# A change to a kernel

A Trainium2 kernel in raw Bass. Each change is traced through the code before it is run; then its result is given, and at the end why.

## The inputs

From the reference program:

~~~python
D_MODEL = 1024
BATCH = 1
SEQ = 256
DEPTH = 2
PLE_DIM = 256
N_EVEN = (DEPTH + 1) // 2
N_ODD = DEPTH // 2
DA_HEADS = 4
DA_HEAD_DIM = 64
DA_V_DIM = 2 * DA_HEAD_DIM
DA_QK_WIDTH = DA_HEADS * 2 * DA_HEAD_DIM
DA_WIDTH = DA_HEADS * DA_V_DIM
ROPE_THETA = 500000.0
ROT_DIM = DA_HEAD_DIM // 4
Q_BLOCK = 128
SC_WIDTH = 512
SC_WIDTH_CONV = 3
EVEN_IN_WIDTH = 3 * DA_QK_WIDTH // 2 * 2 // 2 * 0 + DA_QK_WIDTH * 2 + DA_WIDTH + 3 * SC_WIDTH
GM_WIDTH = D_MODEL
GM_GROUPS = 8
GM_GROUP_CH = GM_WIDTH // GM_GROUPS
GM_CHUNK = 128
D_FF = 2816
N_EXPERTS = 8
TOP_K = 2
MOE_BLOCK = 256
RMS_EPS = 1e-6
LN_EPS = 1e-5
HEAD_DIM = 64
D_MIX = D_MODEL
N_MIXERS = 4
N_GROUP_HEADS = D_MIX // (N_MIXERS * HEAD_DIM)
QB = 128
NEG = -1e30
TINY = 1e-30
BIG = 1e9
SWA_HEADS = N_GROUP_HEADS
SWA_KV_HEADS = 2
SWA_WINDOW = 128
MLA_HEADS = N_GROUP_HEADS
MLA_Q_RANK = 3 * D_MODEL // 16
MLA_KV_RANK = D_MODEL // 8
MLA_NOPE = 64
MLA_ROPE = 32
MLA_V = 64
ROPE_THETA_2 = 10000.0
NSA_CMP_LEN = 32
def setup_inputs(seed=0):
    out = dict(first_inputs(seed))
    for name, value in second_inputs(seed + 1).items():
        if name != "x":
            out[name + "_2"] = value
    return out
def setup_inputs(seed=0):
    import zlib
    import numpy as np
    out = dict(_drawn_inputs(seed))
    spreads = {}
    factors = {'ln_ple': 3.44,
     'c_ln_b': 4.944,
     'norm_mix_g_2': 8.0,
     'norm_mlp_g_2': 4.542,
     'b_ada_2': 2.674,
     'swa_sinks_2': 28.112,
     'mla_q_norm_g_2': 8.0,
     'mla_kv_norm_g_2': 8.0,
     'nsa_cmp_pos_k_2': 8.0,
     'nsa_cmp_pos_v_2': 31.15,
     'nsa_cmp_k_w1_2': 4.334,
     'nsa_cmp_k_w2_2': 4.198,
     'final_norm_g_2': 8.293}
    for name, (base, spread) in spreads.items():
        noise = np.random.default_rng([zlib.crc32(name.encode()), seed]).standard_normal(out[name].shape)
        drawn = base * np.exp(spread * noise) if base else spread * noise
        out[name] = jnp.asarray(drawn.astype(out[name].dtype))
    for name, factor in factors.items():
        out[name] = (out[name] * factor).astype(out[name].dtype)
    return out
~~~

## The kernel

This version passes the check below. Parts that the changes do not touch are left out, as marked.

~~~python
import math
from contextlib import ExitStack
import numpy as np
import concourse.bass as bass
from concourse import mybir
F32 = mybir.dt.float32
F32R = mybir.dt.float32r
I32 = mybir.dt.int32
U32 = mybir.dt.uint32
ALU = mybir.AluOpType
ACT = mybir.ActivationFunctionType
AX = mybir.AxisListType
P = 128
D = 1024
S = 256
KT = D // P
QB = S // P
BANK = 512
SLOT = 2048
# ... lines 20 to 25 stand in the diff
F2 = 4 * D
J2 = F2 // 256
# ... lines 28 to 44 left out
W_CIN = W_PLE0 + 5
W_COUT = W_CIN + 8
W_MOE = W_COUT + 4
W_PLE1 = W_MOE + 3 * J1 * NE
W_BLK = W_PLE1 + 5
B_ADA, B_IN, B_V, B_SMALL, B_CMP, B_OUT, B_MLP = 0, 24, 33, 35, 36, 38, 42
# ... lines 51 to 56 stand in the diff
               ("iota", 8), ("c", 8), ("bada", 64), ("mlag", 6), ("pos", 64), ("nsac", 2 * NCMP), ("ident", P),
               ("cmpw2", 2 * 192), ("before", P), ("slot", 2 * P), ("rot0", P), ("rotm", P), ("cosm", S), ("sinm", S),
# ... lines 59 to 75 left out
def build(nc, a, out):
    stream, consts, pos, lam_in, ln_rows, w_s, sinks, bada_rows, fin_row, x_in = (
        a[n] for n in ("stream", "consts", "pos", "lam", "ln_rows", "w_s", "sinks", "bada_rows", "fin_row", "x"))
    with ExitStack() as ctx:
        def sb(name, shape, dt=F32):
            return ctx.enter_context(nc.sbuf_tensor(name, shape, dt))
        def sem(name):
            return ctx.enter_context(nc.semaphore(name))
        ps = ctx.enter_context(nc.psum_tensor("ps", [P, 8, BANK], F32))
        ring = sb("ring", [P, RING, SLOT])
        w_hi = sb("w_hi", [P, PAIRS, HALF], F32R)
        w_lo = sb("w_lo", [P, PAIRS, HALF], F32R)
        x_hi = sb("x_hi", [P, KT, S], F32R)
        x_lo = sb("x_lo", [P, KT, S], F32R)
        h_hi = sb("h_hi", [P, 2, BANK], F32R)
        h_lo = sb("h_lo", [P, 2, BANK], F32R)
        resid = sb("resid", [P, QB, D])
        xT = sb("xT", [P, KT, S])
# ... lines 94 to 100 stand in the diff
        stat = sb("stat", [P, 16])
        neghalf = sb("neghalf", [P, 8])
        soft = sb("soft", [P, 4, 4, 4])
        csilu = sb("csilu", [P, KT])
# ... lines 105 to 119 left out
        place = sb("place", [P, QB, NE + 1])
        gate = sb("gate", [P, QB, NE + 1])
# ... lines 122 to 126 left out
        def col(name, a=0, n=None):
            lo, hi = COLS[name]
            return con[:, lo + a:(lo + a + n if n is not None else hi)]
        ident = col("ident")
# ... lines 131 to 140 left out
        selg = arena[:, 256:512].rearrange("p (b c) -> p b c", b=QB)
        selT = arena[:, 512:768].rearrange("p (b s) -> p b s", b=QB)
        y_rows = arena[:, 1024:2048]
        act_rows = arena[:, 2048:2560].rearrange("p (q n) -> p q n", q=2)
        hid_rows = arena[:, 2560:3072].rearrange("p (q n) -> p q n", q=2)
        zT = arena[:, 0:NT * S].rearrange("p (t s) -> p t s", s=S)
        v2 = arena[:, 4608:5632].rearrange("p (b n) -> p b n", b=QB)
# ... lines 148 to 165 stand in the diff
        hi_ready = sem("hi_ready")
        lo_ready = sem("lo_ready")
        half_done = sem("half_done")
# ... lines 169 to 182 left out
        normed_hi = sem("normed_hi")
        first_rows = sem("first_rows")
        squared = sem("squared")
        normed = sem("normed")
# ... lines 187 to 210 left out
        act_ready = sem("act_ready")
        hid_ready = sem("hid_ready")
# ... lines 213 to 223 left out
        class Pass:
            def __init__(self, name, chunk, landed, hi_ready, lo_ready, done, first_slot):
                self.chunk, self.landed, self.first = chunk, landed, first_slot
                self.hi_ready, self.lo_ready, self.done = hi_ready, lo_ready, done
                self.sel_ready = sem(name + "sel_ready")
                self.gather_ready = sem(name + "gather_ready")
                self.gathered = sem(name + "gathered")
                self.gathered_hi = sem(name + "gathered_hi")
                self.gathered_lo = sem(name + "gathered_lo")
                self.selT_ready = sem(name + "selT_ready")
                self.selT_kept = sem(name + "selT_kept")
                self.act_ready = sem(name + "act_ready")
                self.hid_ready = sem(name + "hid_ready")
                self.hidT_ready = sem(name + "hidT_ready")
                self.hidT_hi = sem(name + "hidT_hi")
                self.hidT_lo = sem(name + "hidT_lo")
                self.y_kept = sem(name + "y_kept")
                self.scattered = sem(name + "scattered")
                self.merged = sem(name + "merged")
        more_landed = [sem(f"more_landed{r}") for r in range(RING)]
        more_hi = sem("more_hi_ready")
        more_lo = sem("more_lo_ready")
# ... lines 246 to 261 left out
        gates_ready = sem("gates_ready")
# ... lines 263 to 273 stand in the diff
        def bc(ap, n):
            return ap.unsqueeze(2).broadcast_to([ap.shape[0], ap.shape[1], n])
        def rep(ap, n):
            return ap.unsqueeze(1).broadcast_to([ap.shape[0], n, ap.shape[1]])
        block = ctx.enter_context(nc.Block())
        @block.sync
        def _(sp):
            sp.dma_start(resid[:, :, :], x_in.rearrange("(b p) n -> p b n", p=P)).then_inc(resid_in, 16)
# ... lines 282 to 288 stand in the diff
                        sp.wait_ge(lo_ready, lap * (2 * RING) + 2 * (r + 1 - RING))
                        sp.dma_start(ring[:, r, :],
                                     stream[bass.ds(lap * RING + r, 1)].rearrange("a p n -> (a p) n"))\
                            .then_inc(landed[r], 16)
# ... lines 293 to 307 stand in the diff
                sp.dma_start(ring[:, n % RING, :], stream[n]).then_inc(landed[n % RING], 16)
            sp.wait_ge(resid_ready, 12)
            sp.dma_start(out.rearrange("(b p) n -> p b n", p=P), rows[:, :, :]).then_inc(out_done, 16)
            sp.wait_ge(out_done, 16)
        @block.tensor
# ... lines 313 to 319 stand in the diff
                return pe.matmul(out_, lhs[1], rhs[0], start=False, stop=stop)
            unsplit = [0]
            def rowsT(k):
                for n in range(4):
# ... lines 324 to 326 left out
                    for i in range(4):
# ... lines 328 to 335 stand in the diff
                    unsplit[0] = 0
            def feature_tile(m, b, i):
                w = half_slot(m, KT)
                for k in range(KT):
# ... lines 340 to 342 left out
                last.then_inc(half_done, 1)
# ... lines 344 to 349 left out
            def row_tile(m, lhs, b0, start, stop, blocks=QB, branch=False):
# ... lines 351 to 357 left out
                last.then_inc(half_done, 1)
# ... lines 359 to 363 left out
            def value_rows(n0):
                for k in range(KT):
# ... lines 366 to 370 left out
                    if k % 2:
                        last.then_inc(half_done, 1)
# ... lines 373 to 463 left out
            def up(n, banks, j, ready):
                if j >= 2:
                    pe.wait_ge(hid_ready, ready(j - 2))
                for s, b in enumerate(banks):
                    for i in range(2):
                        feature_tile(2 * (n + s) + i, b, i)
# ... lines 470 to 530 left out
            cat_transpose(8)
            pe.wait_ge(catT_kept, 6)
# ... lines 533 to 539 stand in the diff
                                     col("router", k * 8, 8), start=k == 0, stop=k == KT - 1)
            last.then_inc(logits_ready, 1)
            pe.wait_ge(member_ready, 1)
            pe.matmul(ps[:, 1, 0:8], col("before"), member[:, 0, :], start=True, stop=True)
            pe.matmul(ps[:, 1, 8:16], col("before"), member[:, 1, :], start=True, stop=False)
# ... lines 545 to 548 left out
            def gather(w, ready):
                pe.wait_ge(w.sel_ready, ready)
                for half_ in range(2):
                    for i in range(4):
                        f = 4 * half_ + i
                        for t in range(QB):
# ... lines 555 to 561 stand in the diff
                        expert(w, turn, x)
            def expert(w, turn_, x):
                def e(per, plus):
                    return turn_ * (2 * per) + (x * per + plus)
                pe.wait_ge(w.gathered_lo, e(2, 2))
# ... lines 567 to 578 stand in the diff
                    for i in range(2):
                        c = 256 * (j % 2) + i * P
                        last = pe.transpose(ps[:, 2, c:c + P], hid_rows[:, j % 2, i * P:(i + 1) * P], ident)
                    last.then_inc(w.hidT_ready, 1)
                def down(i, j):
                    pe.wait_ge(w.hidT_lo, e(J1, j + 1))
                    for kk in range(2):
# ... lines 586 to 590 left out
                        last.then_inc(w.done, 1)
                n = 0
                for j in range(J1 + 1):
                    if j < J1:
                        up(n, j % 2, 0)
                    if j == 1:
                        pe.wait_ge(w.merged, e(1, 1))
                    if j >= 1:
                        turn(j - 1)
                    if j == 2:
                        for t in range(QB):
# ... lines 602 to 608 stand in the diff
                        n += 1
                gather(w, e(1, 2))
                pe.wait_ge(w.selT_kept, e(1, 1))
                pe.wait_ge(w.y_kept, e(2, 2))
                for t in range(QB):
                    for h in range(2):
# ... lines 615 to 623 stand in the diff
                n0 = W_BLK + l * B_ALL
                pe.wait_ge(c_split, l + 1)
# ... lines 626 to 659 left out
                last.then_inc(half_done, 1)
# ... lines 661 to 670 left out
                for which in range(2):
# ... lines 672 to 678 left out
                    for h in range(2):
# ... lines 680 to 684 left out
                        last.then_inc(half_done, 1)
# ... lines 686 to 709 left out
        def _(dve):
            steps = [0]
            def link(ins):
# ... lines 713 to 728 stand in the diff
                return dve.tensor_tensor(lo, src, hi.bitcast(F32), ALU.subtract)
            roots = [0]
            def root(src, n, scale, eps):
                dve.tensor_scalar(stat[:, 0:n], src, scale, eps, ALU.mult, ALU.add).then_inc(root_asked, 1)
# ... lines 733 to 735 left out
            def norm_rows():
# ... lines 737 to 741 left out
                root(stat[:, 8:10], 2, 1.0 / D, RMS_EPS)
                for t in range(QB):
# ... lines 744 to 755 stand in the diff
                    h, t = b // 2, b % 2
                    dve.wait_ge(rowsT_ready, 4 * k + b + 1)
                    src = ps[:, 4 + b, :].rearrange("p (f s) -> p f s", f=4)
                    dst = xT[:, 4 * h:4 * h + 4, t * P:(t + 1) * P]
                    ins = dve.tensor_tensor(dst, src, bc(gain[:, 4 * h:4 * h + 4], P), ALU.mult)
                    if shift is not None:
# ... lines 762 to 770 stand in the diff
            def add_branch(end, gate=None):
                split_to(2 * end + PAIRS - 1)
                ahead[0] = 2 * end + PAIRS
                branches[0] += 1
                for t in range(QB):
                    if t == 0:
                        dve.wait_ge(first_rows, branches[0])
                    else:
                        dve.wait_ge(half_done, 2 * end)
# ... lines 780 to 878 left out
            def keep_cat(count, before, gain=None):
                for n in range(count):
# ... lines 881 to 884 left out
                    hi = x_hi[at].bitcast(F32)
# ... lines 886 to 994 left out
            def split_ple(layer):
                split(h_hi[:, 0, :], h_lo[:, 0, :], col("ple", 2 * S * layer, 2 * S)).then_inc(ple_split, 1)
# ... lines 997 to 1011 left out
            for t in range(QB):
# ... lines 1013 to 1015 left out
                dve.tensor_tensor(v_rows[:, t, :], v_rows[:, t, :], ln_b, ALU.add).then_inc(vn_ready, 1)
            for t in range(QB):
                for half in range(2):
                    dve.wait_ge(spatial_ready, 2 * t + half + 1)
                    for i in range(4):
                        g = 4 * half + i
                        ins = dve.scalar_tensor_tensor(out=rows[:, t, g * P:(g + 1) * P],
                                                       in0=ps[:, 2 * t + half, i * P:(i + 1) * P],
                                                       scalar=col("bs", g, 1), in1=u_rows[:, t, g * P:(g + 1) * P],
                                                       op0=ALU.add, op1=ALU.mult)
            ins.then_inc(heads_ready, 1)
# ... lines 1027 to 1033 stand in the diff
                link(dve.max(top[:, t, :], logit[:, t, :]))
                link(dve.max_index(topi[:, t, :], top[:, t, :], logit[:, t, :]))
                link(dve.tensor_copy(route[:, t, 0, :], topi[:, t, :]))
                ins = dve.tensor_tensor(route[:, t, 1, 0:1], top[:, t, 1:2], top[:, t, 0:1], ALU.subtract)
# ... lines 1038 to 1065 left out
            link(dve.tensor_scalar(member[:, :, :], member[:, :, :], -1000.0, 1000.0, ALU.mult, ALU.add))
            dve.tensor_tensor(place[:, :, 0:NE], place[:, :, 0:NE], member[:, :, :], ALU.add).then_inc(routed, 1)
# ... lines 1068 to 1080 stand in the diff
                                      ps[:, 6 + h, :].rearrange("p (f c) -> p f c", f=4),
                                      bc(gain(4)[:, 4 * h:4 * h + 4], P), ALU.mult).then_inc(w.gathered, 1)
# ... lines 1083 to 1091 stand in the diff
                with dve.Fori(0, NE // 2) as turn:
                    at = [0]
                    for x in range(2):
                        expert(w, turn, x, at)
            def expert(w, turn, x, at):
                def e(per, plus):
                    return turn * (2 * per) + (x * per + plus)
                def ahead(halves):
                    for m in range(at[0], min(x * EH + halves + PAIRS, BODY)):
                        dve.wait_ge(w.hi_ready, turn * BODY + (2 * w.first + m + 1))
                        a = m % 2 * HALF
                        dve.tensor_tensor(w_lo[:, m % PAIRS, :], ring[:, m // 2 % RING, a:a + HALF],
                                          w_hi[:, m % PAIRS, :].bitcast(F32), ALU.subtract).then_inc(w.lo_ready, 1)
                        at[0] = m + 1
                def lo(j):
                    dve.wait_ge(w.hidT_hi, e(J1, j + 1))
                    c = 256 * (j % 2)
                    dve.tensor_tensor(h_lo[:, j % 2, 0:256], ps[:, 2, c:c + 256], h_hi[:, j % 2, 0:256].bitcast(F32),
                                      ALU.subtract).then_inc(w.hidT_lo, 1)
                for j in range(J1):
# ... lines 1112 to 1115 left out
                    dve.wait_ge(w.act_ready, e(J1, j + 1))
                    dve.tensor_tensor(hid_rows[:, j % 2, :], act_rows[:, j % 2, :], ps[:, j % 2, 256:512], ALU.mult)\
                        .then_inc(w.hid_ready, 1)
                    if j == 3:
                        dve.wait_ge(w.selT_ready, e(1, 1))
# ... lines 1121 to 1124 left out
                take(w, [e(2, 3), e(2, 4)])
                for t in range(QB):
                    dve.wait_ge(w.scattered, e(2, t + 1))
# ... lines 1128 to 1137 stand in the diff
            split_ple(1)
            norm(5, gain(5))
            slots_done(W_PLE1 + 5)
# ... lines 1141 to 1150 left out
            for l in range(2):
                n0 = W_BLK + l * B_ALL
                for part in range(4):
                    slots_done(n0 + B_ADA + 4 * (part + 1))
                    for h in range(2):
# ... lines 1156 to 1161 left out
                        dve.tensor_reduce(ada[:, c:c + 4], ff[:, 2, :].rearrange("p (f s) -> p f s", f=4), AX.X,
                                          ALU.add).then_inc(ada_taken, 1)
# ... lines 1164 to 1242 left out
        def _(act):
            steps = [0]
            def link(ins):
# ... lines 1246 to 1263 stand in the diff
                if norms[0]:
                    act.wait_ge(resid_ready, norms[0])
                act.activation(rows[:, 1, :], resid[:, 1, :], ACT.Square, accum_out=stat[:, 9:10]).then_inc(squared, 1)
                norms[0] += 1
            def norm_hi(k):
                square_rows()
                for b in range(4):
                    h, t = b // 2, b % 2
                    act.wait_ge(gained, 4 * k + b + 1)
                    at = slice(None), slice(4 * h, 4 * h + 4), slice(t * P, (t + 1) * P)
                    act.activation(x_hi[at], xT[at], ACT.Copy).then_inc(normed_hi, 1)
# ... lines 1275 to 1283 left out
            act.activation(csilu[:, :], col("c"), ACT.Silu).then_inc(csilu_ready, 1)
            def keep_tiles(dst, count, n0, first=0):
                for s in range(first, count):
                    slots_done(n0 + s + 1)
                    act.activation(dst[:, 2 * s:2 * s + 2, :].rearrange("p a s -> p (a s)"),
                                   ps[:, s % 4, :], ACT.Copy).then_inc(projT_kept, 1)
# ... lines 1290 to 1320 left out
            def keep_cat(count, before, gain=None):
                for n in range(count):
                    act.wait_ge(catT_ready, before + n + 1)
                    t, half = (n, 0) if count == 2 else (n // 2, n % 2)
                    act.activation(x_hi[:, 4 * half:4 * half + 4, t * P:(t + 1) * P],
                                   ps[:, 4 + 2 * t + half, :].rearrange("p (f s) -> p f s", f=4),
                                   ACT.Copy, scale=1.0 if gain is None else gain).then_inc(catT_hi, 1)
            def activations(j, done, func, paired):
                slots_done(done)
                act.activation(acth[:, j % 2, :], ps[:, (2 if paired else 1) * (j % 2), :], func)\
                    .then_inc(act_ready, 1)
# ... lines 1332 to 1342 left out
            act.activation(v1.rearrange("p b n -> p (b n)"), bank(4, 2), ACT.Copy).then_inc(vrows_kept, 1)
# ... lines 1344 to 1360 left out
            norm_hi(3)
            for part, dst in enumerate((u_rows, v_rows)):
                slots_done(W_CIN + 4 * part + 4)
                for b in range(4):
                    act.activation(dst[:, b // 2, (b % 2) * BANK:(b % 2 + 1) * BANK], ps[:, 4 * part + b, :], ACT.Gelu)\
# ... lines 1366 to 1381 stand in the diff
                    for x in range(2):
                        expert(w, turn, x, at)
            def expert(w, turn, x, at):
                def e(per, plus):
                    return turn * (2 * per) + (x * per + plus)
                def ahead(halves):
                    for m in range(at[0], min(x * EH + halves + PAIRS, BODY)):
                        n, a = m // 2, m % 2 * HALF
                        act.wait_ge(w.landed[n % RING],
                                    turn * (16 * (BODY // 2 // RING)) + 16 * (w.first // RING + n // RING + 1))
                        if m >= PAIRS:
                            act.wait_ge(w.done, turn * BODY + (2 * w.first + m + 1 - PAIRS))
                        act.activation(w_hi[:, m % PAIRS, :], ring[:, n % RING, a:a + HALF], ACT.Copy)\
                            .then_inc(w.hi_ready, 1)
                        at[0] = m + 1
                def done(halves):
                    ahead(halves)
                    act.wait_ge(w.done, turn * BODY + (2 * w.first + x * EH + halves))
                ahead(0)
                def hi(j):
                    act.wait_ge(w.hidT_ready, e(J1, j + 1))
                    c = 256 * (j % 2)
                    act.activation(h_hi[:, j % 2, 0:256], ps[:, 2, c:c + 256], ACT.Copy).then_inc(w.hidT_hi, 1)
                for j in range(J1):
# ... lines 1406 to 1409 left out
                    act.activation(act_rows[:, j % 2, :], ps[:, j % 2, 0:256], ACT.Silu).then_inc(w.act_ready, 1)
                    if j == 2:
                        act.wait_ge(w.selT_ready, e(1, 1))
                        act.activation(selT.rearrange("p b s -> p (b s)"), ps[:, 3, 0:256], ACT.Copy)\
                            .then_inc(w.selT_kept, 1)
                ahead(EH - 2)
                hi(J1 - 1)
                done(EH)
                for h in range(2):
# ... lines 1419 to 1429 stand in the diff
            square_rows()
            for l in range(2):
# ... lines 1432 to 1442 left out
                act.activation(flat0[:, 0:2 * S], flat0[:, 0:2 * S], ACT.Sqrt).then_inc(latroot_ready, 1)
# ... lines 1444 to 1448 left out
                act.activation(v2.rearrange("p b n -> p (b n)"), bank(4, 2), ACT.Copy).then_inc(vrows_kept, 1)
# ... lines 1450 to 1452 left out
                act.activation(vm.rearrange("p b n -> p (b n)"), bank(6), ACT.Copy).then_inc(mlaheads_kept, 1)
# ... lines 1454 to 1458 left out
                act.activation(vcmp[0:NCMP, :], ps[0:NCMP, 7, 64:128], ACT.Copy).then_inc(cmp_kept, 1)
# ... lines 1460 to 1480 left out
                pool.tensor_tensor(stat[:, 0:w], stat[:, 0:w], neghalf[:, 0:w], ALU.pow).then_inc(root_ready, 1)
# ... lines 1482 to 1489 stand in the diff
def row_slots(w):
    return [row_tiles(w[j:j + 256], 2) for j in range(0, w.shape[0], 256)]
def swiglu_slots(w1, w3, w2, up_slots):
    a, b, c = up_slots(w1), up_slots(w3), row_slots(w2)
    out = []
    for j in range(J1 + 1):
        if j < J1:
# ... lines 1497 to 1502 stand in the diff
    slots = []
    w = np.asarray(i["a_w_in"])[0]
    slots += tile_slots(w[:, 0:1024]) + tile_slots(w[:, 1536:3072])
# ... lines 1506 to 1508 left out
    slots += swiglu_slots(*(np.asarray(i[n])[0] for n in ("ffn_w1", "ffn_w3", "ffn_w2")), tile_slots)
    pg, pp = np.asarray(i["ple_gate"]), np.asarray(i["ple_proj"])
    slots += row_slots(pg[0]) + row_slots(pp[0])
    w = np.asarray(i["c_w_in"])[0]
# ... lines 1513 to 1520 stand in the diff
        sh1, sc1, g1, sh2, sc2, g2 = (w[:, n * D:(n + 1) * D] for n in range(6))
        for part in (sh1, sc1, sh2, sc2, g1, g2):
            slots += row_slots(part)
# ... lines 1524 to 1562 left out
    stream = np.stack(slots)
# ... lines 1564 to 1652 left out
~~~

## The check

Each version is built for the chip and then run in the instruction-level simulator with its race detector on. The run must end, and the outputs must be finite and agree with the reference within bounds. A version can fail by a data race, a semaphore race, a deadlock, NaN or inf, wrong values, a read of memory that it has not written, or a refusal by the build. The simulator fills memory that was never written with NaN and refuses most reads of bytes that still belong to an earlier tile.

## Change 1, to the kernel above

~~~diff
--- before.py
+++ after.py
@@ -20,6 +20,7 @@
 HALF = SLOT // 2
 RING = 6
 PAIRS = 3
+MOE_PAIRS = 4
 F1 = 2816
 NE = 8
 J1 = F1 // 256
@@ -51,6 +52,33 @@
 B_ALL = B_MLP + 2 * J2
 SLOTS = W_BLK + 2 * B_ALL
 LATENT_SLOTS = 6
+def buffers_of_halves():
+    moe = range(2 * W_MOE, 2 * W_PLE1)
+    buffer = [(m - moe.start) % MOE_PAIRS if m in moe else m % PAIRS for m in range(2 * SLOTS)]
+    held, before = {}, []
+    for m, b in enumerate(buffer):
+        before.append(held.get(b, -1))
+        held[b] = m
+    return buffer, before
+BUFFER, BEFORE = buffers_of_halves()
+def reach(done):
+    m = done
+    while m < 2 * SLOTS and BEFORE[m] < done:
+        m += 1
+    return m
+STEPS = NE * J1
+def up_slot(s):
+    return W_MOE + (3 * s - 1 if s else 0)
+def down_slot(s):
+    return W_MOE + (3 * s + 4 if s < STEPS - 1 else 3 * s + 2)
+def slots_by_expert():
+    out = []
+    for e in range(NE):
+        for j in range(J1 + 1):
+            s = e * J1 + j
+            out += [up_slot(s), up_slot(s) + 1] if j < J1 else []
+            out += [down_slot(s - 1)] if j >= 1 else []
+    return out
 COLS = {}
 _at = 0
 for _n, _w in [("gain", 80), ("subln", 1), ("conv", 12), ("invf", 1), ("bs", 8), ("router", 64),
@@ -94,7 +122,6 @@
         rows = sb("rows", [P, QB, D])
         ff = sb("ff", [P, 3, BANK])
         arena = sb("arena", [P, 8192])
-        score = sb("score", [P, 2, 4, S + 1])
         grow = sb("grow", [P, 2, D])
         con = sb("con", [P, NCOLS])
         ones = sb("ones", [P, P])
@@ -148,18 +175,25 @@
         qm = arena[:, 5632:6656].rearrange("p (h s) -> p h s", h=4)
         km = arena[:, 6656:7680].rearrange("p (h s) -> p h s", h=4)
         vm = arena[:, 7680:8192].rearrange("p (b n) -> p b n", b=QB)
-        flat0 = score[:, 0].rearrange("p a b -> p (a b)")
-        flat1 = score[:, 1].rearrange("p a b -> p (a b)")
-        blk = flat1[:, 0:512].rearrange("p (v l n) -> p v l n", v=2, n=16)
         blk_hi, blk_lo = (v[:, :, :].rearrange("p q n -> p (q n)")[:, 0:512]
                           .rearrange("p (v l n) -> p v l n", v=2, n=16) for v in (h_hi, h_lo))
         acth = ff[:, 0:2]
         top_at = (nc.sbuf_usable_end - 2 * 4 * KT * P) // 64 * 64
-        assert nc.sbuf_base <= top_at, (nc.sbuf_base, top_at)
+        score_at = (top_at - 4 * 2 * 4 * (S + 1)) // 64 * 64
+        assert nc.sbuf_base <= score_at, (nc.sbuf_base, score_at)
+        score = nc.alloc_sbuf_tensor_at("score", [P, 2, 4, S + 1], F32, offset=score_at)
+        w_hi3 = nc.alloc_sbuf_tensor_at("w_hi3", [P, HALF], F32R, offset=score_at)
+        w_lo3 = nc.alloc_sbuf_tensor_at("w_lo3", [P, HALF], F32R, offset=score_at + 4 * HALF)
         probT = nc.alloc_sbuf_tensor_at("probT", [P, 2, 8, P], F32, offset=top_at)
         c_hi = nc.alloc_sbuf_tensor_at("c_hi", [P, KT, P], F32R, offset=top_at)
         c_lo = nc.alloc_sbuf_tensor_at("c_lo", [P, KT, P], F32R, offset=top_at + 4 * KT * P)
         lat_hi, lat_lo = (v[:, 0:6, :].rearrange("p (v a) n -> p v (a n)", a=2) for v in (c_hi, c_lo))
+        flat0 = score[:, 0].rearrange("p a b -> p (a b)")
+        flat1 = score[:, 1].rearrange("p a b -> p (a b)")
+        blk = flat1[:, 0:512].rearrange("p (v l n) -> p v l n", v=2, n=16)
+        def half_buffer(m):
+            b = BUFFER[m]
+            return (w_hi[:, b, :], w_lo[:, b, :]) if b < PAIRS else (w_hi3[:, :], w_lo3[:, :])
         def bank(b, n=1):
             return ps[:, b:b + n, :].rearrange("p b n -> p (b n)")
         landed = [sem(f"landed{r}") for r in range(RING)]
@@ -263,11 +297,11 @@
         dve_step = sem("dve_step")
         act_step = sem("act_step")
         pool_step = sem("pool_step")
-        first_pass = Pass("moe_", 0, landed, hi_ready, lo_ready, half_done, W_MOE)
+        moe = Pass("moe_", 0, landed, hi_ready, lo_ready, half_done, W_MOE)
         second_pass = Pass("more_", 1, more_landed, more_hi, more_lo, more_done, 0)
         EH = 2 * 3 * J1
         BODY = 2 * EH
-        assert BODY // 2 % RING == 0 and BODY % PAIRS == 0 and W_MOE % RING == 0 and 2 * W_MOE % PAIRS == 0
+        assert BODY // 2 % RING == 0 and BODY % PAIRS == 0 and W_MOE % RING == 0
         def overflowing(eng):
             eng.wait_ge(routed, 1)
             return eng.value_load(most_i[0:1, 0:1], min_val=0, max_val=S) > P
@@ -282,7 +316,7 @@
             for r in range(RING):
                 sp.dma_start(ring[:, r, :], stream[r]).then_inc(landed[r], 16)
             laps = SLOTS // RING
-            moe0, moe1 = W_MOE // RING, (W_MOE + 3 * J1 * NE) // RING
+            moe1 = (W_MOE + 3 * J1 * NE) // RING
             def laps_of(start, end):
                 with sp.Fori(start, end) as lap:
                     for r in range(RING):
@@ -293,15 +327,11 @@
             laps_of(1, moe1)
             with sp.If(overflowing(sp)):
                 sp.wait_ge(lo_ready, 2 * moe1 * RING)
-                for r in range(RING):
-                    sp.dma_start(ring[:, r, :], stream[W_MOE + r]).then_inc(more_landed[r], 16)
-                with sp.Fori(1, moe1 - moe0) as lap:
-                    for r in range(RING):
-                        sp.wait_ge(more_lo, lap * (2 * RING) + 2 * (r + 1 - RING))
-                        sp.dma_start(ring[:, r, :],
-                                     stream[bass.ds(lap * RING + (W_MOE + r), 1)].rearrange("a p n -> (a p) n"))\
-                            .then_inc(more_landed[r], 16)
-                sp.wait_ge(more_lo, 2 * (moe1 - moe0) * RING)
+                for i, n in enumerate(slots_by_expert()):
+                    if i >= RING:
+                        sp.wait_ge(more_lo, 2 * (i + 1 - RING))
+                    sp.dma_start(ring[:, i % RING, :], stream[n]).then_inc(more_landed[i % RING], 16)
+                sp.wait_ge(more_lo, 2 * len(slots_by_expert()))
             laps_of(moe1, laps)
             for n in range(laps * RING, SLOTS):
                 sp.wait_ge(lo_ready, 2 * (n + 1 - RING))
@@ -313,7 +343,7 @@
         def _(pe):
             def half_slot(m, shape):
                 pe.wait_ge(lo_ready, m + 1)
-                return [w[:, m % PAIRS, :].rearrange("p (k n) -> p k n", k=shape) for w in (w_hi, w_lo)]
+                return [w.rearrange("p (k n) -> p k n", k=shape) for w in half_buffer(m)]
             def product(out_, lhs, rhs, start, stop):
                 pe.matmul(out_, lhs[0], rhs[0], start=start, stop=False)
                 pe.matmul(out_, lhs[0], rhs[1], start=False, stop=False)
@@ -328,8 +358,10 @@
                         f = slice((4 * h + i) * P, (4 * h + i + 1) * P)
                         last = pe.transpose(ps[:, 4 + n, i * P:(i + 1) * P], rows[:, t, f], ident)
                     last.then_inc(rowsT_ready, 1)
-                pe.wait_ge(normed, 4 * k + 2)
-                unsplit[0] = 4 * k + 4
+                if k == 4:
+                    return
+                pe.wait_ge(normed, 4 * (k - (k > 4)) + 2)
+                unsplit[0] = 4 * (k - (k > 4)) + 4
             def x_tile(k):
                 if k == KT // 2 and unsplit[0]:
                     pe.wait_ge(normed, unsplit[0])
@@ -533,7 +565,6 @@
             row_product(W_COUT, 4, branch=True)
             rowsT(4)
             pe.wait_ge(gained, 20)
-            unsplit[0] = 0
             for t in range(QB):
                 for k in range(KT):
                     last = pe.matmul(ps[:, 0, t * 8:(t + 1) * 8], xT[:, k, t * P:(t + 1) * P],
@@ -555,7 +586,67 @@
                             last = pe.matmul(ps[:, 6 + half_, i * P:(i + 1) * P], rows[:, t, f * P:(f + 1) * P],
                                              sel[:, t, :], start=t == 0, stop=t == 1)
                     last.then_inc(w.gather_ready, 1)
-            def experts(w):
+            def moe_up(m, k0, s, c0):
+                w = half_slot(m, 2)
+                for i in range(2):
+                    k = k0 + i
+                    last = product(ps[:, s % 2, :], [v[:, k, c0:c0 + P] for v in (x_hi, x_lo)],
+                                   [v[:, i, :] for v in w], k == 0, k == KT - 1)
+                last.then_inc(half_done, 1)
+            def moe_turn(s):
+                pe.wait_ge(moe.hid_ready, s + 1)
+                for i in range(2):
+                    c = 256 * (s % 2) + i * P
+                    last = pe.transpose(ps[:, 2, c:c + P], hid_rows[:, s % 2, i * P:(i + 1) * P], ident)
+                last.then_inc(moe.hidT_ready, 1)
+            def moe_down(s):
+                e, j = s // J1, s % J1
+                pe.wait_ge(moe.hidT_lo, s + 1)
+                if j == 0 and e >= 1:
+                    pe.wait_ge(moe.y_kept, 2 * e)
+                for kk in range(2):
+                    w = half_slot(2 * down_slot(s) + kk, 1)
+                    for h in range(2):
+                        last = product(ps[:, 4 + h, :], [v[:, s % 2, kk * P:(kk + 1) * P] for v in (h_hi, h_lo)],
+                                       [v[:, 0, h * BANK:(h + 1) * BANK] for v in w],
+                                       j == 0 and kk == 0, j == J1 - 1 and kk == 1)
+                    last.then_inc(half_done, 1)
+            def moe_scatter(e, t):
+                if t == 0:
+                    pe.wait_ge(moe.selT_kept, e + 1)
+                    if e >= 1:
+                        pe.wait_ge(moe.merged, 2 * e)
+                else:
+                    pe.wait_ge(moe.merged, 2 * e + 1)
+                for h in range(2):
+                    last = pe.matmul(ps[:, 6 + h, :], selT[:, t, :], y_rows[:, h * BANK:(h + 1) * BANK],
+                                     start=True, stop=True)
+                last.then_inc(moe.scattered, 1)
+            def moe_step(s):
+                e, j = s // J1, s % J1
+                n, c0 = up_slot(s), P * (e % 2)
+                if j == 0:
+                    pe.wait_ge(moe.gathered_lo, 2 * e + 2)
+                if s >= 2:
+                    pe.wait_ge(moe.hid_ready, s - 1)
+                for h in range(2):
+                    moe_up(2 * n + h, 2 * h, s, c0)
+                if s >= 1:
+                    moe_turn(s - 1)
+                if e >= 1 and j in (2, 3):
+                    moe_scatter(e - 1, j - 2)
+                if j == 5:
+                    for t in range(QB):
+                        last = pe.transpose(ps[:, 3, t * P:(t + 1) * P], selg[:, t, :], ident)
+                    last.then_inc(moe.selT_ready, 1)
+                if j == 7 and e + 1 < NE:
+                    pe.wait_ge(moe.merged, 2 * e)
+                    gather(moe, e + 2)
+                for h in range(2):
+                    moe_up(2 * (n + 1) + h, 4 + 2 * h, s, c0)
+                if s >= 1:
+                    moe_down(s - 1)
+            def more_experts(w):
                 gather(w, 1)
                 with pe.Fori(0, NE // 2) as turn:
                     for x in range(2):
@@ -567,12 +658,13 @@
                 def weights(i, k):
                     pe.wait_ge(w.lo_ready, turn_ * BODY + (2 * w.first + x * EH + i + 1))
                     return [v[:, (x * EH + i) % PAIRS, :].rearrange("p (k n) -> p k n", k=k) for v in (w_hi, w_lo)]
-                def up(i, b, c):
+                def up(i, b, k0):
                     for h in range(2):
-                        m = weights(2 * i + h, 4)
-                        for k in range(4):
-                            last = product(ps[:, b, c:c + 256], [v[:, 4 * h + k, 0:P] for v in (x_hi, x_lo)],
-                                           [v[:, k, :] for v in m], h == 0 and k == 0, h == 1 and k == 3)
+                        m = weights(2 * i + h, 2)
+                        for k in range(2):
+                            kk = k0 + 2 * h + k
+                            last = product(ps[:, b, :], [v[:, kk, 0:P] for v in (x_hi, x_lo)],
+                                           [v[:, k, :] for v in m], kk == 0, kk == KT - 1)
                         last.then_inc(w.done, 1)
                 def turn(j):
                     pe.wait_ge(w.hid_ready, e(J1, j + 1))
@@ -602,7 +694,7 @@
                             last = pe.transpose(ps[:, 3, t * P:(t + 1) * P], selg[:, t, :], ident)
                         last.then_inc(w.selT_ready, 1)
                     if j < J1:
-                        up(n + 1, j % 2, 256)
+                        up(n + 1, j % 2, 4)
                         n += 2
                     if j >= 1:
                         down(n, j - 1)
@@ -615,9 +707,16 @@
                         last = pe.matmul(ps[:, (4, 2)[t] + h, :], selT[:, t, :], y_rows[:, h * BANK:(h + 1) * BANK],
                                          start=True, stop=True)
                     last.then_inc(w.scattered, 1)
-            experts(first_pass)
+            gather(moe, 1)
+            for s in range(STEPS):
+                moe_step(s)
+            moe_turn(STEPS - 1)
+            moe_down(STEPS - 1)
+            pe.wait_ge(moe.y_kept, 2 * NE)
+            for t in range(QB):
+                moe_scatter(NE - 1, t)
             with pe.If(overflowing(pe)):
-                experts(second_pass)
+                more_experts(second_pass)
             rowsT(5)
             ple(1, W_PLE1)
             for l in range(2):
@@ -713,16 +812,17 @@
                 steps[0] += 1
                 ins.then_inc(dve_step, 1)
                 dve.wait_ge(dve_step, steps[0])
-            split_at, split_end = [0], [2 * W_MOE]
+            split_at, split_end = [0], [2 * W_PLE1]
             def split_to(m_end):
                 for m in range(split_at[0], min(m_end, split_end[0])):
                     dve.wait_ge(hi_ready, m + 1)
                     a = m % 2 * HALF
-                    dve.tensor_tensor(w_lo[:, m % PAIRS, :], ring[:, m // 2 % RING, a:a + HALF],
-                                      w_hi[:, m % PAIRS, :].bitcast(F32), ALU.subtract).then_inc(lo_ready, 1)
+                    hi, lo = half_buffer(m)
+                    dve.tensor_tensor(lo, ring[:, m // 2 % RING, a:a + HALF], hi.bitcast(F32), ALU.subtract)\
+                        .then_inc(lo_ready, 1)
                     split_at[0] = m + 1
             def slots_done(n):
-                split_to(2 * n + PAIRS)
+                split_to(reach(2 * n))
                 dve.wait_ge(half_done, 2 * n)
             def split(hi, lo, src):
                 link(dve.tensor_copy(hi, src))
@@ -744,12 +844,12 @@
                     dve.tensor_scalar(rows[:, t, :], resid[:, t, :], stat[:, t:t + 1], None, ALU.mult)\
                         .then_inc(rows_scaled, 1)
             ahead = [0]
-            def norm(k, gain, shift=None):
+            def norm(k, gain, shift=None, splits=True):
                 norm_rows()
                 split_to(ahead[0])
                 def lo(b):
                     h, t = b // 2, b % 2
-                    dve.wait_ge(normed_hi, 4 * k + b + 1)
+                    dve.wait_ge(normed_hi, 4 * (k - (k > 4)) + b + 1)
                     at = slice(None), slice(4 * h, 4 * h + 4), slice(t * P, (t + 1) * P)
                     dve.tensor_tensor(x_lo[at], xT[at], x_hi[at].bitcast(F32), ALU.subtract).then_inc(normed, 1)
                 for b in range(4):
@@ -762,9 +862,10 @@
                         link(ins)
                         ins = dve.tensor_tensor(dst, dst, bc(shift[:, 4 * h:4 * h + 4], P), ALU.add)
                     ins.then_inc(gained, 1)
-                    if b >= 1:
+                    if b >= 1 and splits:
                         lo(b - 1)
-                lo(3)
+                if splits:
+                    lo(3)
             def gain(k):
                 return col("gain", 8 * k, 8)
             branches = [0]
@@ -1027,7 +1128,7 @@
             keep_cat(4, 2)
             add_branch(W_COUT + 4)
             dve.wait_ge(resid_ready, 4)
-            norm(4, gain(4))
+            norm(4, gain(4), splits=False)
             dve.wait_ge(logits_ready, 1)
             link(dve.tensor_copy(logit[:, :, :].rearrange("p b e -> p (b e)"), ps[:, 0, 0:16]))
             for t in range(QB):
@@ -1068,13 +1169,13 @@
             dve.wait_ge(routed, 1)
             def select(w, n):
                 rank = col("slot", w.chunk * P, P)
+                e = slice(n, n + 1) if isinstance(n, int) else bass.ds(n, 1)
                 for t in range(QB):
-                    pl = place[:, t, bass.ds(n, 1)]
+                    pl = place[:, t, e]
                     dve.tensor_scalar(sel[:, t, :], rank, pl, None, ALU.is_equal)
-                    ins = dve.tensor_scalar(selg[:, t, :], rank, pl, gate[:, t, bass.ds(n, 1)],
-                                            ALU.is_equal, ALU.mult)
+                    ins = dve.tensor_scalar(selg[:, t, :], rank, pl, gate[:, t, e], ALU.is_equal, ALU.mult)
                 ins.then_inc(w.sel_ready, 1)
-            def take(w, counts):
+            def take(w, counts, c0=0):
                 for h in range(2):
                     dve.wait_ge(w.gather_ready, counts[h])
                     dve.tensor_tensor(xT[:, 4 * h:4 * h + 4, 0:P],
@@ -1083,9 +1184,33 @@
                 for h in range(2):
                     dve.wait_ge(w.gathered_hi, counts[h])
                     f = slice(4 * h, 4 * h + 4)
-                    dve.tensor_tensor(x_lo[:, f, 0:P], xT[:, f, 0:P], x_hi[:, f, 0:P].bitcast(F32), ALU.subtract)\
-                        .then_inc(w.gathered_lo, 1)
-            def experts(w):
+                    dve.tensor_tensor(x_lo[:, f, c0:c0 + P], xT[:, f, 0:P], x_hi[:, f, c0:c0 + P].bitcast(F32),
+                                      ALU.subtract).then_inc(w.gathered_lo, 1)
+            def moe_lo(s):
+                dve.wait_ge(moe.hidT_hi, s + 1)
+                c = 256 * (s % 2)
+                dve.tensor_tensor(h_lo[:, s % 2, 0:256], ps[:, 2, c:c + 256], h_hi[:, s % 2, 0:256].bitcast(F32),
+                                  ALU.subtract).then_inc(moe.hidT_lo, 1)
+            def moe_merge(e, t):
+                dve.wait_ge(moe.scattered, 2 * e + t + 1)
+                dve.tensor_tensor(resid[:, t, :], resid[:, t, :], bank(6, 2), ALU.add).then_inc(moe.merged, 1)
+            def moe_step(s):
+                e, j = s // J1, s % J1
+                n = up_slot(s)
+                if s >= 1:
+                    split_to(reach(2 * (n + 1)))
+                    moe_lo(s - 1)
+                split_to(reach(2 * (n + 2)))
+                dve.wait_ge(moe.act_ready, s + 1)
+                dve.tensor_tensor(hid_rows[:, s % 2, :], act_rows[:, s % 2, :], ps[:, s % 2, 256:512], ALU.mult)                    .then_inc(moe.hid_ready, 1)
+                if e >= 1 and j in (2, 3):
+                    moe_merge(e - 1, j - 2)
+                if j == 6 and e + 1 < NE:
+                    dve.wait_ge(moe.selT_ready, e + 1)
+                    select(moe, e + 1)
+                if j == 8 and e + 1 < NE:
+                    take(moe, [2 * e + 3, 2 * e + 4], P * ((e + 1) % 2))
+            def more_experts(w):
                 select(w, 0)
                 take(w, [1, 2])
                 dve.memset(most[:, 2:3], 0.0).then_inc(w.merged, 1)
@@ -1128,10 +1253,19 @@
                     ins = dve.tensor_tensor(resid[:, t, :], resid[:, t, :], bank((4, 2)[t], 2), ALU.add)
                 ins.then_inc(w.merged, 1)
                 dve.wait_ge(w.merged, e(1, 2))
-            experts(first_pass)
+            select(moe, 0)
+            take(moe, [1, 2])
+            for s in range(STEPS):
+                moe_step(s)
+            split_to(reach(2 * down_slot(STEPS - 1)))
+            moe_lo(STEPS - 1)
+            split_to(2 * W_PLE1)
+            for t in range(QB):
+                moe_merge(NE - 1, t)
+            dve.wait_ge(moe.merged, 2 * NE)
             with dve.If(overflowing(dve)):
-                experts(second_pass)
-            split_at[0], split_end[0] = 2 * W_PLE1, 2 * SLOTS
+                more_experts(second_pass)
+            split_end[0] = 2 * SLOTS
             split_to(2 * W_PLE1 + PAIRS)
             dve.memset(most[:, 1:2], 0.0).then_inc(resid_ready, 1)
             dve.wait_ge(resid_ready, 5)
@@ -1246,18 +1380,17 @@
                 steps[0] += 1
                 ins.then_inc(act_step, 1)
                 act.wait_ge(act_step, steps[0])
-            split_at, split_end = [0], [2 * W_MOE]
+            split_at, split_end = [0], [2 * W_PLE1]
             def split_to(m_end):
                 for m in range(split_at[0], min(m_end, split_end[0])):
                     n, a = m // 2, m % 2 * HALF
                     act.wait_ge(landed[n % RING], 16 * (n // RING + 1))
-                    if m >= PAIRS:
-                        act.wait_ge(half_done, m + 1 - PAIRS)
-                    act.activation(w_hi[:, m % PAIRS, :], ring[:, n % RING, a:a + HALF], ACT.Copy)\
-                        .then_inc(hi_ready, 1)
+                    if BEFORE[m] >= 0:
+                        act.wait_ge(half_done, BEFORE[m] + 1)
+                    act.activation(half_buffer(m)[0], ring[:, n % RING, a:a + HALF], ACT.Copy).then_inc(hi_ready, 1)
                     split_at[0] = m + 1
             def slots_done(n):
-                split_to(2 * n + PAIRS)
+                split_to(reach(2 * n))
                 act.wait_ge(half_done, 2 * n)
             norms = [0]
             def square_rows():
@@ -1366,16 +1499,39 @@
                         .then_inc(gelu_done, 1)
             keep_cat(4, 2)
             split_to(2 * (W_COUT + 4))
-            norm_hi(4)
+            square_rows()
             act.wait_ge(route_asked, 1)
             for t in range(QB):
                 act.activation(route[:, t, 1, 1:2], route[:, t, 1, 0:1], ACT.Exp).then_inc(route_exp, 1)
-            def take(w, counts):
+            def take(w, counts, c0=0):
                 for h in range(2):
                     act.wait_ge(w.gathered, counts[h])
                     f = slice(4 * h, 4 * h + 4)
-                    act.activation(x_hi[:, f, 0:P], xT[:, f, 0:P], ACT.Copy).then_inc(w.gathered_hi, 1)
-            def experts(w):
+                    act.activation(x_hi[:, f, c0:c0 + P], xT[:, f, 0:P], ACT.Copy).then_inc(w.gathered_hi, 1)
+            def moe_hi(s):
+                act.wait_ge(moe.hidT_ready, s + 1)
+                c = 256 * (s % 2)
+                act.activation(h_hi[:, s % 2, 0:256], ps[:, 2, c:c + 256], ACT.Copy).then_inc(moe.hidT_hi, 1)
+            def keep_y(e):
+                slots_done(down_slot(e * J1 + J1 - 1) + 1)
+                for h in range(2):
+                    act.activation(y_rows[:, h * BANK:(h + 1) * BANK], ps[:, 4 + h, :], ACT.Copy)                        .then_inc(moe.y_kept, 1)
+            def moe_step(s):
+                e, j = s // J1, s % J1
+                n = up_slot(s)
+                if j == 1 and e >= 1:
+                    keep_y(e - 1)
+                if s >= 1:
+                    split_to(reach(2 * (n + 1)))
+                    moe_hi(s - 1)
+                slots_done(n + 2)
+                act.activation(act_rows[:, s % 2, :], ps[:, s % 2, 0:256], ACT.Silu).then_inc(moe.act_ready, 1)
+                if j == 5:
+                    act.wait_ge(moe.selT_ready, e + 1)
+                    act.activation(selT.rearrange("p b s -> p (b s)"), ps[:, 3, 0:256], ACT.Copy)                        .then_inc(moe.selT_kept, 1)
+                if j == 8 and e + 1 < NE:
+                    take(moe, [2 * e + 3, 2 * e + 4], P * ((e + 1) % 2))
+            def more_experts(w):
                 take(w, [1, 2])
                 with act.Fori(0, NE // 2) as turn:
                     at = [0]
@@ -1419,11 +1575,16 @@
                     act.activation(y_rows[:, h * BANK:(h + 1) * BANK], ps[:, 4 + h, :], ACT.Copy)\
                         .then_inc(w.y_kept, 1)
                 take(w, [e(2, 3), e(2, 4)])
-            experts(first_pass)
+            take(moe, [1, 2])
+            for s in range(STEPS):
+                moe_step(s)
+            split_to(reach(2 * down_slot(STEPS - 1)))
+            moe_hi(STEPS - 1)
+            keep_y(NE - 1)
             with act.If(overflowing(act)):
-                experts(second_pass)
+                more_experts(second_pass)
             act.dma_start(ln_g, fin_row[0].partition_broadcast(P)).then_inc(fin_in, 16)
-            split_at[0], split_end[0] = 2 * W_PLE1, 2 * SLOTS
+            split_end[0] = 2 * SLOTS
             split_to(2 * W_PLE1 + PAIRS)
             norm_hi(5)
             ple(1)
@@ -1482,8 +1643,6 @@
 def row_tiles(w, k):
     n = w.shape[-1]
     return np.ascontiguousarray(w.reshape(k, P, n).transpose(1, 0, 2)).reshape(P, k * n)
-def column_slots(w):
-    return [row_tiles(w[:, j:j + 256], KT) for j in range(0, w.shape[1], 256)]
 def tile_slots(w):
     return [np.concatenate([row_tiles(w[:, j + a:j + a + P], KT) for a in (0, P)], 1)
             for j in range(0, w.shape[1], 2 * P)]
@@ -1497,6 +1656,12 @@
             out += [a[j], b[j]]
         if j >= 1:
             out.append(c[j - 1])
+    return out
+def expert_ups(w1, w3):
+    out = []
+    for j in range(J1):
+        both = np.concatenate([w[:, 256 * j:256 * (j + 1)] for w in (w1, w3)], 1)
+        out.append([row_tiles(both[0:512], 4), row_tiles(both[512:1024], 4)])
     return out
 def lay_out(i):
     f = np.float32
@@ -1513,8 +1678,13 @@
     slots += row_slots(w[:, 0:1024]) + row_slots(w[:, 1024:2048])
     slots += row_slots(np.asarray(i["c_w_out"])[0])
     m1, m3, m2 = (np.asarray(i[n])[0] for n in ("moe_w1", "moe_w3", "moe_w2"))
+    ups, downs = [], []
     for e in range(NE):
-        slots += swiglu_slots(m1[e], m3[e], m2[e], column_slots)
+        ups += expert_ups(m1[e], m3[e])
+        downs += row_slots(m2[e])
+    for s in range(STEPS + 1):
+        slots += ups[s] if s < STEPS else []
+        slots += [downs[s - 1]] if s >= 1 else []
     slots += row_slots(pg[1]) + row_slots(pp[1])
     for l in range(2):
         w = np.asarray(i["w_ada_2"])[l]
~~~

### Trace

1. The diff in order.
- Constants: `MOE_PAIRS = 4`, tables `BUFFER`, `BEFORE`, `reach`, `up_slot`, `down_slot`, `slots_by_expert`.
- SBUF: `score` moves to `score_at`; `w_hi3` and `w_lo3` lie over it; `half_buffer(m)` picks a buffer.
- Names: `moe` replaces `first_pass`; one term of the assert goes.
- SP: the overflow stream becomes 264 unrolled DMAs.
- PE: `half_slot`, `rowsT` (k == 4 returns early, `normed` counts shift), `moe_*` functions, `more_experts` with 512-wide ups.
- DVE: `split_end` from 2*W_MOE to 2*W_PLE1, `slots_done` through `reach`, `norm(..., splits=False)`, `select`, `take`, `moe_step`.
- ACT: the same `split_end`, a `BEFORE` wait, `norm_hi(4)` becomes `square_rows()`, `moe_step`, `keep_y`.
- Host: `expert_ups`, with downs placed one step late.

2. SBUF overlay. `score` takes 4*2*4*257 = 8224 bytes; `w_hi3` plus `w_lo3` take 8192 and fit. The new buffer is first used by relative half 3, whose `BEFORE` is -1. ACT reaches it only after relative half 2, whose `BEFORE` is 2*W_MOE-1, so `act.wait_ge(half_done, BEFORE[m] + 1)` has seen all W_COUT products. The printed lines show no score use between W_CIN and the MoE.

3. Slot order. The host lays out u0 u0', then u1 u1' d0, then u2 u2' d1. `up_slot(1)` is offset 2 and `up_slot(2)` is 5; `down_slot(0)` is 4, `down_slot(86)` is 262 and `down_slot(87)` is 3*87+2 = 263. PE in step s takes 3s-1, 3s, 3s+1. Both agree, with 264 slots in total. `slots_by_expert` gives 33 per expert, also 264.

4. Is each up product right? A half of 1024 columns is two k tiles of 512. `moe_up(2 * n + h, 2 * h, ...)` covers k 0..3 and the second call k 4..7; start is at k 0 and stop at k 7, on bank s%2. W1 fills columns 0:256 and W3 fills 256:512, as ACT and DVE read them. `more_experts` uses `kk = k0 + 2 * h + k` on the same layout. Both close.

5. Banks in the new loop.
- Banks 0/1: step s waits `hid_ready` s-1, which is step s-2 consumed.
- Bank 2: turn(s-1) follows down(s-2), which waited `hidT_lo` s-1, so both halves of the previous step are read and no collision remains.
- Bank 3: the next transposes follow `moe_scatter`, which waited `selT_kept`.
- Banks 4/5: down with j == 0 waits `y_kept` 2e.
- Banks 6/7: gather at j == 7 waits `merged` 2e. The scatter of that expert comes after `gathered_lo` 2e+4 at the next j == 0.

6. Shifted counts. `norm(4)` makes no `normed` or `normed_hi`. For k = 5 both sides use 4*(5-1) = 16 as base, equal to the count of four earlier norms. `gained` still counts 20 at norm 4, which `pe.wait_ge(gained, 20)` needs. This closes.

7. `reach`. Outside the MoE, `BEFORE[m] = m-3`, so `reach(d)` is d+3, the old value. In the middle of the MoE it is d+4. At the exit, relative 528 has `BEFORE` 524 and 531 has 528. Ring waits are unchanged.

8. The entry to the MoE. The cap `split_end` was 2*W_MOE and is now 2*W_PLE1 on both engines. Which calls relied on the cap? With W_MOE = W_COUT + 4, DVE runs `add_branch(W_COUT + 4)`, whose first line is `split_to(2 * end + PAIRS - 1)` = `split_to(2*W_MOE + 2)`. Before, `min(m_end, split_end[0])` cut that to 2*W_MOE. Now the loop includes m = 2*W_MOE and 2*W_MOE+1, and each begins with `dve.wait_ge(hi_ready, m + 1)`. So DVE needs `hi_ready` ≥ 2*W_MOE+1, then +2, before any part of the residual add.

9. Does ACT supply these? Its order is `slots_done(W_CIN + 8)` inside the gelu loop, `keep_cat(4, 2)`, `split_to(2 * (W_COUT + 4))`, `square_rows()`, `act.wait_ge(route_asked, 1)`, the Exps, `take(moe, [1, 2])`, and `moe_step(0)`. The gelu loop reaches 2*W_COUT+3. The explicit split covers m < 2*W_MOE, so `hi_ready` stands at exactly 2*W_MOE. `keep_cat` on ACT holds no split in its printed body. No line is left out between the gelu loop and this place.

10. Can ACT pass `square_rows()` and reach a later split? Its body is printed: `if norms[0]: act.wait_ge(resid_ready, norms[0])`, then the Square. Norms 0..3 have been done, so it waits for `resid_ready` 4. DVE itself waits `resid_ready` 4 directly after `add_branch(W_COUT + 4)`, which marks it as that branch's signal; the increment itself is in a left-out part. Could it come earlier? Even so, the next ACT wait is `route_asked`, which DVE asks for only after `norm(4)`, `logits_ready` and the top-k work, all behind the blocked `add_branch`. The first ACT split beyond 2*W_MOE is in `moe_step(0)`, behind `take`, which needs `gathered` from DVE. Either way the cycle stands.

11. Could another engine raise `hi_ready`? Its only printed increment is in ACT's `split_to`; the second pass uses `more_hi`. Nor can reordering help, since a wait holds the issuing engine's own stream. With real numbers: DVE waits for `hi_ready` 2*W_MOE+1, ACT has made 2*W_MOE, and ACT waits for DVE. PE completes W_COUT and then stops in `rowsT(4)` for rows that DVE has not scaled. SP stops once the ring is full, on `lo_ready`. All engines stand.

12. Is there a similar wait in `norm`? `split_to(ahead[0])` asks for 2*W_MOE+3, the same lack, met later. At the MoE exit ACT runs `split_to(2 * W_PLE1 + PAIRS)` before `norm_hi(5)`, and DVE does the same before its memset, so that place is matched.

13. Weighing. The new expert loop, the banks, the layout and the overlay hold on paper. The fault is the lifted cap: DVE demands two MoE halves inside the W_COUT branch while ACT converts them only after routing. No data-dependent branch or schedule avoids it, and it comes before any new MoE instruction. The forecast is a deadlock at `add_branch(W_COUT + 4)`.

Verdict before the run: it deadlocks (chance of passing: 4 in 100).

### Result

The version deadlocked.

~~~text
DeadlockException: Deadlock detected!
simulate(): machine quiescent with 61 timeline(s) still parked — deadlock:
  core 0 I-15496: parked on SemWait { wait: SyncWait { sync_type: semaphore, id: 106, ant_name: Some("hi_ready"), wait_mode: sem_ge_imm, wait_value: Some(133), wait_reg: None }, receive_overhead_ns: 7 }
  core 0 I-20181: parked on SemWait { wait: SyncWait { sync_type: semaphore, id: 150, ant_name: Some("resid_ready"), wait_mode: sem_ge_imm, wait_value: Some(4), wait_reg: None }, receive_overhead_ns: 8 }
[cut]
~~~

## Trying a fix

Steps 8 to 10 found it: `hi_ready` 133 is DVE's wait for half 132, which is 2*W_MOE, inside `add_branch(W_COUT + 4)`; `resid_ready` 4 is ACT's wait in `square_rows()`. ACT must convert halves 132 to 134 first, covering step 12 too.

~~~diff
--- before.py
+++ after.py
@@ -1499,5 +1499,5 @@
                         .then_inc(gelu_done, 1)
             keep_cat(4, 2)
-            split_to(2 * (W_COUT + 4))
+            split_to(2 * (W_COUT + 4) + PAIRS)
             square_rows()
             act.wait_ge(route_asked, 1)
~~~

ACT now raises `hi_ready` to 135, exactly what `ahead[0]` asks. Halves 132, 133 and 134 wait for `half_done` 130, 131 and 132, which PE reaches from W_COUT halves already split. Half 135 stays for `moe_step(0)`, so the score overlay is not entered earlier. The new risk is small; the larger one is a race or wrong count in the expert loop, which the deadlock kept from running. Chance of passing: 77 in 100.

The patched version passed the check.

The run confirms that the wait cycle is gone and that the expert loop behind it passes in the simulator; the patched version was not run on a chip. The patch cures the fault with no new signal and gives up no part of the change. By the printed code, holding `split_end` at `2 * W_MOE` on DVE until after `norm(4)` and on ACT until after the `square_rows()` in its place should also do, at the cost of the early conversion (not run).

## Why change 1 failed

The deciding rule comes from the code: a wait whose only increment lies behind another wait of the same cycle is never met. Before the change, `min(m_end, split_end[0])` cut DVE's look-ahead at the half where ACT's own split ended, so the two agreed. The Trainium skill's page "Debugging Trainium Hangs" lists unsatisfiable semaphore waits as a cause of hangs, so a chip would hang too (not run).

The trace in hindsight. The forecast was right, and steps 8 to 10 decided it. Step 10 rested partly on a left-out `resid_ready` increment; the parked wait shows that it had not come. Step 11's stop of PE in `rowsT(4)` also leans on left-out lines, and the printed message does not show it. The second lack, named in step 12, is closed in the patched version by the same line. The pass also supports, in the simulator, what steps 2 to 7 close on the overlay, slot order, banks and counts of the first pass. Nothing printed shows whether the run took the overflow branch, so `slots_by_expert` in step 3 and `more_experts` in step 4 rest on the trace alone.

To carry over. When a change raises a cap that two engines share on a look-ahead loop, recount at the old boundary how far each engine's next split call now reaches, and check that the producer issues that many increments before it waits for any signal that the consumer gives only after that call.
